# A change to a kernel

A Trainium2 kernel in Tile for eight cores. Each change is traced through the code before it is run; then its result is given, and at the end why.

## The inputs

From the reference program:

~~~python
D_MODEL = 2048
BATCH = 1
SEQ = 512
DEPTH = 1
CONV_GROUPS = 8
CONV_WIDTH = D_MODEL // 2
CONV_K = 3
SGU_GROUPS = 8
SGU_WIDTH = D_MODEL // 2
SGU_GROUP_DIM = SGU_WIDTH // SGU_GROUPS
CHUNK = 128
N_BRANCH = 2
BRANCH_WIDTH = CONV_WIDTH
D_IN = 3 * CONV_WIDTH + 2 * SGU_WIDTH + N_BRANCH * D_MODEL
N_EXPERT_GROUPS = 4
EXPERTS_PER_GROUP = 8
N_EXPERTS = N_EXPERT_GROUPS * EXPERTS_PER_GROUP
TOP_K = 2
D_EXPERT = D_MODEL // 4
MOE_BLOCK = 128
EPS = 1e-6
kernel_name = "hybrid_conv_sgu_hmoe_block"
_drawn_inputs = setup_float32
def setup_float32(seed: int = 0) -> dict:
    key = jax.random.key(0)
    ks = jax.random.split(key, 24)
    def nrm(k, shape, scale):
        return jax.random.normal(k, shape, jnp.float32) * scale
    d = D_MODEL
    return {
        "x": nrm(ks[0], (BATCH, SEQ, d), 1.0),
        "norm1_g": 1.0 + nrm(ks[1], (DEPTH, d), 0.02),
        "w_in": nrm(ks[2], (DEPTH, d, D_IN), d ** -0.5),
        "b_gate": nrm(ks[3], (DEPTH, N_BRANCH * d), 0.02),
        "conv_w": nrm(ks[4], (DEPTH, CONV_K, CONV_WIDTH), CONV_K ** -0.5),
        "ln_v_g": 1.0 + nrm(ks[5], (DEPTH, SGU_WIDTH), 0.02),
        "ln_v_b": nrm(ks[6], (DEPTH, SGU_WIDTH), 0.02),
        "sgu_w": nrm(ks[7], (DEPTH, SGU_GROUPS, CHUNK, CHUNK), CHUNK ** -0.5),
        "sgu_b": 1.0 + nrm(ks[8], (DEPTH, SGU_GROUPS, CHUNK), 0.02),
        "w_branch": nrm(ks[9], (DEPTH, N_BRANCH, BRANCH_WIDTH, d), BRANCH_WIDTH ** -0.5),
        "w_out": nrm(ks[10], (DEPTH, d, d), d ** -0.5),
        "norm2_g": 1.0 + nrm(ks[11], (DEPTH, d), 0.02),
        "router_g": nrm(ks[12], (DEPTH, d, N_EXPERT_GROUPS), d ** -0.5),
        "router_g_b": nrm(ks[13], (DEPTH, N_EXPERT_GROUPS), 0.01),
        "router_e": nrm(ks[14], (DEPTH, d, N_EXPERTS), d ** -0.5),
        "router_e_b": nrm(ks[15], (DEPTH, N_EXPERTS), 0.01),
        "w_gate": nrm(ks[16], (DEPTH, N_EXPERTS, d, D_EXPERT), d ** -0.5),
        "w_up": nrm(ks[17], (DEPTH, N_EXPERTS, d, D_EXPERT), d ** -0.5),
        "w_down": nrm(ks[18], (DEPTH, N_EXPERTS, D_EXPERT, d), D_EXPERT ** -0.5),
        "final_g": 1.0 + nrm(ks[19], (d,), 0.02),
    }
def setup_float32(seed=0):
    import zlib
    import numpy as np
    out = dict(_drawn_inputs(seed))
    spreads = {}
    factors = {'b_gate': 3.573,
     'ln_v_g': 18.981,
     'ln_v_b': 21.524,
     'sgu_b': 14.431,
     'router_g_b': 17.749,
     'router_e_b': 22.021,
     'final_g': 8.479,
     'norm2_g': 4.738}
    for name, (base, spread) in spreads.items():
        noise = np.random.default_rng([zlib.crc32(name.encode()), seed]).standard_normal(out[name].shape)
        drawn = base * np.exp(spread * noise) if base else spread * noise
        out[name] = __import__('jax').numpy.asarray(drawn.astype(out[name].dtype))
    for name, factor in factors.items():
        out[name] = (out[name] * factor).astype(out[name].dtype)
    return out
def setup_inputs():
    return {k: jnp.asarray(v).astype(jnp.bfloat16) for k, v in setup_float32(0).items()}
~~~

## The kernel

This version passes the check below. Parts that the changes do not touch are left out, as marked.

~~~python
import concourse.bass as bass
from concourse import mybir
from concourse.masks import make_identity
F32 = mybir.dt.float32
BF = mybir.dt.bfloat16
F16 = mybir.dt.float16
I32 = mybir.dt.int32
U32 = mybir.dt.uint32
AF = mybir.ActivationFunctionType
OP = mybir.AluOpType
AX = mybir.AxisListType
G = [list(range(8))]
KB = 1024
EPS = 1e-6
SC = 2.0 ** -6
ALL = ("core_a", "core_b", "hbm")
def input_shard_spec():
    return {
        "w_gate": (None, ALL, None, None),
        "w_up": (None, ALL, None, None),
        "w_down": (None, ALL, None, None),
        "w_branch": (None, None, None, ALL),
# ... lines 23 to 29 left out
def kernel(tc, ins, outs):
    nc = tc.nc
    pid = nc.partition_id()
    V, S, T, P = nc.vector, nc.scalar, nc.tensor, nc.gpsimd
    ybuf = nc.dram_tensor("ybuf", [33, 128, 256], BF)
    ZROW = 4096.0
    loads = []
    def load(out, in_, depth=3, eng=None, after=None):
        d = (eng or nc.sync).dma_start(out=out, in_=in_)
        if depth and len(loads) >= depth:
            tc.add_manual_dep(
                d.ins, loads[-depth].ins.name,
                mybir.DependencyInfo(mybir.DependencyClass.Sync, mybir.DependencyReason.DATA),
                reason="bound the loads in flight")
        if after is not None:
            tc.add_manual_dep(
                d.ins, after.ins.name,
                mybir.DependencyInfo(mybir.DependencyClass.Sync, mybir.DependencyReason.DATA),
                reason="leave the queues to the exchange")
        if depth:
            loads.append(d)
        return d
    win = ins["w_in"].rearrange("o (k p) n -> p (o k) n", p=128)
    with tc.sbuf_pool(name="big", bufs=1) as big, tc.sbuf_pool(name="cst", bufs=1) as cst, tc.psum_pool(name="psum", bufs=1) as pp:
        banks = [pp.tile([128, 512], F32, name="bank%d" % i) for i in range(8)]
        turn = {"ps": 0, "pst": 0}
        def ps():
            turn["ps"] += 1
            return banks[turn["ps"] % 6]
        def pst(dt):
            turn["pst"] += 1
            return banks[6 + turn["pst"] % 2][:, 0:256].bitcast(dt)
        def bt(name, shape, dt, off):
            return big.tile(shape, dt, name=name, offset=off)
        x_tok = bt("x_tok", [128, 4, 2048], BF, 0)
        y_all = bt("y_all", [128, 8, 2, 512], F16, 160 * KB)
        xnT = bt("xnT", [128, 16, 512], F16, 96 * KB)
        m_all = bt("m_all", [128, 8, 2, 512], F16, 112 * KB)
        def ct(name, shape, dt):
            return cst.tile(shape, dt, name=name)
        st_all = ct("st_all", [128, 8, 24], F32)
        lg_all = ct("lg_all", [128, 8, 148], F32)
# ... lines 72 to 81 left out
        xmine = bt("xmine", [128, 4, 256], BF, 92 * KB)
# ... lines 83 to 92 left out
        prt = ct("prt", [128, 148], F32)
        make_identity(nc, id32[:])
        V.tensor_copy(out=id16[:], in_=id32[:])
# ... lines 96 to 108 left out
        V.tensor_copy(out=idb[:], in_=id32[:])
# ... lines 110 to 112 left out
        xr = ins["x"].rearrange("o (t p) d -> p (o t) d", p=128)
        Y = nc.sync
# ... lines 115 to 120 left out
        for n in "uc":
            for q in range(2):
                load(wins[n][:, q * 8:(q + 1) * 8, :], win[:, q * 8:(q + 1) * 8, bass.ds(pid * 128 + offs[n], 128)])
        for r in range(2):
            Y.dma_start(out=rows[32 + 2 * r:34 + 2 * r, :],
                        in_=ins["b_gate"][0:1, bass.ds(pid * 256 + 2048 * r, 256)].rearrange("o (k p) -> (o k) p", p=128))
        Y.dma_start(out=rows[36:39, :], in_=ins["conv_w"].rearrange("o k p -> (o k) p"))
        Y.dma_start(out=wst[:], in_=ins["sgu_w"].rearrange("o g t s -> t (o g s)"))
        Y.dma_start(out=sgb[:], in_=ins["sgu_b"].rearrange("o g t -> o (g t)"))
        for n in "ab":
            for q in range(2):
                load(wins[n][:, q * 8:(q + 1) * 8, :], win[:, q * 8:(q + 1) * 8, bass.ds(pid * 128 + offs[n], 128)])
        Y.dma_start(out=lng[:], in_=ins["ln_v_g"].broadcast_to([128, 128]))
        Y.dma_start(out=lnb[:], in_=ins["ln_v_b"].broadcast_to([128, 128]))
        gw = []
        for r in range(2):
            w = bt("wing%d" % r, [128, 16, 256], BF, (64 + 8 * r) * KB)
            for q in range(2):
                load(w[:, q * 8:(q + 1) * 8, :], win[:, q * 8:(q + 1) * 8, bass.ds(pid * 256 + 5120 + 2048 * r, 256)])
            gw.append(w)
        w_br = bt("w_br", [128, 16, 256], BF, 80 * KB)
        for q in range(2):
            load(w_br[:, q * 8:(q + 1) * 8, :], ins["w_branch"][:, q].rearrange("o (k p) n -> p (o k) n", p=128))
        w_out = bt("w_out", [128, 16, 256], BF, 128 * KB)
        for q in range(2):
            load(w_out[:, q * 8:(q + 1) * 8, :], ins["w_out"].rearrange("o (k p) n -> p (o k) n", p=128)[:, q * 8:(q + 1) * 8, :])
        Y.dma_start(out=xmine[:], in_=xr[:, :, bass.ds(pid * 256, 256)])
        Y.dma_start(out=g2bc[:], in_=ins["norm2_g"][0:1, bass.ds(pid * 256, 256)].broadcast_to([128, 256]))
        Y.dma_start(out=rbias[:, 0:4], in_=ins["router_g_b"][0:1, :].broadcast_to([128, 4]))
        Y.dma_start(out=rbias[:, 4:36], in_=ins["router_e_b"][0:1, :].broadcast_to([128, 32]))
        Y.dma_start(out=rt[:, :, 0:4], in_=ins["router_g"][0, bass.ds(pid * 256, 256), :].rearrange("(k p) n -> p k n", p=128))
        Y.dma_start(out=rt[:, :, 4:36], in_=ins["router_e"][0, bass.ds(pid * 256, 256), :].rearrange("(k p) n -> p k n", p=128))
        Y.dma_start(out=fgbc[:], in_=ins["final_g"].rearrange("(o d) -> o d", o=1)[0:1, bass.ds(pid * 256, 256)].broadcast_to([128, 256]))
        if True:
            with tc.sbuf_pool(name="mix", bufs=1) as mx:
                def mt(name, shape, dt, bufs=1):
                    return mx.tile(shape, dt, name=name, tag=name, bufs=bufs)
                with tc.collective(replica_groups=G, shared_outs=[st_all[:], y_all[:], m_all[:]], sems=5) as cc:
                    V.memset(onesel[:], 1.0)
                    P.affine_select(out=onesel[:], in_=onesel[:], pattern=[[1, 8], [0, 128]], compare_op=OP.is_equal, fill=0.0, base=0, channel_multiplier=-1)
                    P.iota(tab[:], pattern=[[128, 32]], base=-1, channel_multiplier=0, allow_small_or_imprecise_dtypes=True)
                    V.memset(tab[:].rearrange("p (r l) -> p r l", l=4)[:, :, 3], 1e6)
                    def small_cols(r0, r1):
                        pt = pst(BF)
                        T.transpose(pt[:, 0:r1 - r0], rows[r0:r1, :], idb[r0:r1, r0:r1])
                        V.tensor_copy(out=cols[:, r0:r1], in_=pt[:, 0:r1 - r0])
# ... lines 167 to 170 left out
                    pv = ps()
                    def vmm(k):
                        T.matmul(pv[:], lhsT=wins["v"][:, k, :], rhs=xnT[:, k, :], start=(k == 0), stop=(k == 15))
                    for k in range(16):
                        p = pst(BF)
                        for t in range(4):
                            T.transpose(p[:, t * 128:(t + 1) * 128], x_tok[:, t, k * 128:(k + 1) * 128], idb[:])
                        V.tensor_scalar(xnT[:, k, :], p[:], cols[:, k:k + 1], None, op0=OP.mult)
                        if k >= 2:
                            vmm(k - 2)
# ... lines 181 to 185 left out
                    vmm(15)
                    def proj(w, c0=0):
                        p = ps()
                        for k in range(16):
                            T.matmul(p[:], lhsT=w[:, k, c0:c0 + 128], rhs=xnT[:, k, :], start=(k == 0), stop=(k == 15))
                        return p
                    V.tensor_reduce(out=ss[:], in_=ssc[:], axis=AX.X, op=OP.add)
                    V.tensor_scalar(ss[:], ss[:], 1.0 / 2048, EPS, op0=OP.mult, op1=OP.add)
                    P.tensor_tensor(out=ss[:], in0=ss[:], in1=nhalf[:], op=OP.pow)
                    diag = bt("diag", [128, 4, 128], F16, 144 * KB)
                    for t in range(4):
                        V.tensor_scalar(diag[:, t, :], id32[:], ss[:, t:t + 1], None, op0=OP.mult)
                    pu = proj(wins["u"])
                    prb = ps()
# ... lines 200 to 205 left out
                    V.tensor_tensor(out=tv[:], in0=pv[:], in1=rbc[:], op=OP.mult)
                    S.activation(out=gv[:], in_=tv[:], func=AF.Gelu_apprx_tanh)
                    gu = mt("gu", [128, 512], F32)
                    V.tensor_tensor(out=gu[:], in0=pu[:], in1=rbc[:], op=OP.mult)
                    S.activation(out=gu[:], in_=gu[:], func=AF.Gelu_apprx_tanh)
                    V.tensor_tensor(out=rbc2[:], in0=rbc[:], in1=rbc[:], op=OP.mult)
                    pc = proj(wins["c"])
                    pvt = pst(F16)
                    for t in range(4):
                        T.transpose(pvt[:, t * 128:(t + 1) * 128], gv[:, t * 128:(t + 1) * 128], id16[:])
                    small_cols(32, 39)
                    vt = mt("vt", [128, 4, 128], F32)
                    V.tensor_copy(out=vt[:].rearrange("p a b -> p (a b)"), in_=pvt)
                    st = mt("st", [128, 4, 6], F32)
                    for t in range(4):
                        V.bn_stats(out=st[:, t, :], in_=vt[:, t, :])
                    cc.remote_dma_broadcast_einops(st_all[:], st[:].rearrange("p a b -> p (a b)"), remote_sem=cc.sems[0], repeat="R p f -> S p R f")
                    cc.wait_inc(cc.sems[0], 16, acquire=[st_all[:]])
                    cpre = bt("cpre", [128, 512], F32, 152 * KB)
                    V.tensor_tensor(out=cpre[:], in0=pc[:], in1=rbc2[:], op=OP.mult)
# ... lines 226 to 229 left out
                    y = mt("y", [128, 2, 512], F16)
                    def send_y(r):
                        cc.remote_dma_broadcast_einops(y_all[:, :, r, :], y[:, r, :], remote_sem=cc.sems[1 + r], repeat="R p f -> S p R f")
                        cc.wait_inc(cc.sems[1 + r], 16, acquire=[y_all[:, :, r, :]])
                    pxa = proj(wins["a"])
                    xc = mt("xc", [128, 514], F32)
# ... lines 236 to 252 left out
                    V.tensor_tensor(out=vt[:], in0=vt[:], in1=lng[:].unsqueeze(1).broadcast_to([128, 4, 128]), op=OP.mult)
                    V.tensor_tensor(out=vh[:], in0=vt[:], in1=lnb[:].unsqueeze(1).broadcast_to([128, 4, 128]), op=OP.add)
                    V.scalar_tensor_tensor(y[:, 0, :], pb[:], SC, cv[:], op0=OP.mult, op1=OP.mult)
                    send_y(0)
                    gs = {}
                    def gate(d, r):
                        pg = proj(gw[r], d * 128)
                        g = bt("g%d%d" % (d, r), [128, 512], F16, (88 + 2 * d + r) * KB)
                        tg = mt("tg", [128, 512], F32, 2)
                        V.tensor_tensor(out=tg[:], in0=pg[:], in1=rbc[:], op=OP.mult)
                        S.activation(out=g[:], in_=tg[:], func=AF.Sigmoid, bias=cols[:, 32 + 2 * r + d:33 + 2 * r + d])
                        gs[d, r] = g
                    gate(0, 0)
                    pm = ps()
                    for t in range(4):
                        T.matmul(pm[:, t * 128:(t + 1) * 128], lhsT=vh[:, t, :], rhs=wsT[:], start=True, stop=False)
                        T.matmul(pm[:, t * 128:(t + 1) * 128], lhsT=ones_r[:], rhs=sgb[:], start=False, stop=True)
                    V.scalar_tensor_tensor(y[:, 1, :], pm[:], SC, gu[:], op0=OP.mult, op1=OP.mult)
                    send_y(1)
                    m = bt("m", [128, 2, 512], F16, 136 * KB)
                    for d in range(2):
                        for g in ([(0, 1), (1, 0)] if d == 0 else [(1, 1)]):
                            gate(*g)
                        tmp = []
                        for r in range(2):
                            pbr = ps()
                            for k in range(8):
                                T.matmul(pbr[:], lhsT=w_br[:, r * 8 + k, d * 128:(d + 1) * 128], rhs=y_all[:, k, r, :], start=(k == 0), stop=(k == 7))
                            tt = bt("br%d" % r, [128, 512], F32, (138 + 2 * r) * KB)
                            V.tensor_tensor(out=tt[:], in0=pbr[:], in1=gs[d, r][:], op=OP.mult)
                            tmp.append(tt)
                        V.tensor_tensor(out=m[:, d, :], in0=tmp[0][:], in1=tmp[1][:], op=OP.add)
                        cc.remote_dma_broadcast_einops(m_all[:, :, d, :], m[:, d, :], remote_sem=cc.sems[3 + d], repeat="R p f -> S p R f")
                        cc.wait_inc(cc.sems[3 + d], 16, acquire=[m_all[:, :, d, :]])
                    m_send = cc.last_trigger
                hTok = bt("hTok", [128, 8, 4, 256], BF, 160 * KB)
                with tc.collective(replica_groups=G, shared_outs=[lg_all[:], hTok[:]], sems=5) as cc:
                    V.tensor_scalar(xmine[:], xmine[:], SC, None, op0=OP.mult)
                    hg = bt("hg", [128, 4, 256], F16, 152 * KB)
                    hb = bt("hb", [128, 4, 256], BF, 154 * KB)
                    hgT = bt("hgT", [128, 2, 512], F16, 156 * KB)
                    jh = bt("jh", [128, 256], BF, 158 * KB)
                    pl = ps()
                    phs = [ps() for t in range(4)]
                    for d in range(2):
                        for t in range(4):
                            for r in range(8):
                                T.matmul(phs[t][:, 0:256], lhsT=m_all[:, r, d, t * 128:(t + 1) * 128], rhs=w_out[:, 2 * r + d, :], start=(d + r == 0), stop=(d + r == 8))
                    for t in range(4):
                        ph = phs[t]
                        V.tensor_tensor(out=h[:, t, :], in0=ph[:, 0:256], in1=xmine[:, t, :], op=OP.add)
                        V.tensor_tensor(out=hg[:, t, :], in0=h[:, t, :], in1=g2bc[:], op=OP.mult)
                        S.activation(out=jh[:], in_=h[:, t, :], func=AF.Square, accum_out=prt[:, 16 + t:17 + t])
                        pt = pst(F16)
                        for d in range(2):
                            T.transpose(pt[:, d * 128:(d + 1) * 128], hg[:, t, d * 128:(d + 1) * 128], id16[:])
                        S.copy(out=hgT[:, :, t * 128:(t + 1) * 128], in_=pt[:, 0:256].rearrange("p (d c) -> p d c", d=2))
                        V.tensor_copy(out=hb[:, t, :], in_=hg[:, t, :])
                        for d in range(2):
                            T.matmul(pl[:, t * 36:(t + 1) * 36], lhsT=hgT[:, d, t * 128:(t + 1) * 128], rhs=rt[:, d, :], start=(d == 0), stop=(d == 1))
                        if t == 3:
                            plv = pl[:, 0:144].rearrange("p (t n) -> p t n", n=36)
                            V.tensor_copy(out=prt[:, 20:148].rearrange("p (t n) -> p t n", n=32), in_=plv[:, :, 4:36])
                            S.copy(out=prt[:, 0:16].rearrange("p (t n) -> p t n", n=4), in_=plv[:, :, 0:4])
                            cc.remote_dma_broadcast_einops(lg_all[:], prt[:], remote_sem=cc.sems[0], repeat="R p f -> S p R f")
                            cc.wait_inc(cc.sems[0], 16, acquire=[lg_all[:]])
                        cc.remote_dma_broadcast_einops(hTok[:, :, t, :], hb[:, t, :], remote_sem=cc.sems[1 + t], repeat="R p f -> S p R f")
                        cc.wait_inc(cc.sems[1 + t], 16, acquire=[hTok[:, :, t, :]])
                    last_send = cc.last_trigger
        order.__exit__(None, None, None)
        wg, wu, wd = [], [], []
        for e in range(4):
            o = 48 * KB * (e % 3)
            a = bt("wg%d" % e, [128, 16, 512], BF, o)
            b = bt("wu%d" % e, [128, 16, 512], BF, o + 16 * KB)
            c = bt("wd%d" % e, [128, 4, 2048], BF, o + 32 * KB)
            for w, n in ((a, "w_gate"), (b, "w_up")):
                src = ins[n][0, e].rearrange("(k p) n -> p k n", p=128)
                for q in range(4):
                    load(w[:, q * 4:(q + 1) * 4, :], src[:, q * 4:(q + 1) * 4, :],
                         after=None if e == 0 else m_send if e == 1 and n == "w_gate" else last_send)
            src = ins["w_down"][0, e].rearrange("(k p) n -> p k n", p=128)
            for q in range(4):
                load(c[:, :, q * 512:(q + 1) * 512], src[:, :, q * 512:(q + 1) * 512], after=last_send if e else None)
            wg.append(a), wu.append(b), wd.append(c)
        fin = bt("fin", [128, 8, 4, 129], F32, 48 * KB)
        y3 = bt("y3", [128, 8, 256], BF, 168 * KB)
        with tc.sbuf_pool(name="moe", bufs=1) as mo:
            def mt(name, shape, dt, bufs=1):
                return mo.tile(shape, dt, name=name, tag=name, bufs=bufs)
            order = tc.manual_schedule(engines={mybir.EngineType.DVE, mybir.EngineType.PE})
            order.__enter__()
            lg = mt("lg", [128, 148], F32)
            lgr = lg_all[:].rearrange("p r f -> p f r")
            V.tensor_reduce(out=lg[:, 0:20], in_=lgr[:, 0:20, :], axis=AX.X, op=OP.add)
            rstd = mt("rstd", [128, 4], F32)
            V.tensor_scalar(rstd[:], lg[:, 16:20], 1.0 / 2048, EPS * SC * SC, op0=OP.mult, op1=OP.add)
            P.tensor_tensor(out=rstd[:], in0=rstd[:], in1=nhalf[:], op=OP.pow)
            V.tensor_reduce(out=lg[:, 20:148], in_=lgr[:, 20:148, :], axis=AX.X, op=OP.add)
            Lg = lg[:, 0:16].rearrange("p (t n) -> p t n", n=4)
            Le = lg[:, 20:148].rearrange("p (t n) -> p t n", n=32)
            V.tensor_tensor(out=Lg, in0=Lg, in1=rstd[:].unsqueeze(2).broadcast_to([128, 4, 4]), op=OP.mult)
            V.tensor_tensor(out=Le, in0=Le, in1=rstd[:].unsqueeze(2).broadcast_to([128, 4, 32]), op=OP.mult)
            V.tensor_tensor(out=Lg, in0=Lg, in1=rbias[:, 0:4].unsqueeze(1).broadcast_to([128, 4, 4]), op=OP.add)
            V.tensor_tensor(out=Le, in0=Le, in1=rbias[:, 4:36].unsqueeze(1).broadcast_to([128, 4, 32]), op=OP.add)
            gm = mt("gm", [128, 4], F32)
            V.tensor_reduce(out=gm[:], in_=Lg, axis=AX.X, op=OP.max)
# ... lines 360 to 379 left out
            M = mt("M", [128, 4, 32], BF)
# ... lines 381 to 393 left out
            r1 = mt("r1", [128, 4, 4], F32)
            V.tensor_tensor(out=r1[:], in0=pk[:, 0:4, bass.ds(pid * 4, 4)], in1=M[:, :, bass.ds(pid * 4, 4)], op=OP.mult)
            sel = mt("sel", [128, 4, 4, 128], BF)
            def build_sel(e):
                for t in range(4):
                    V.tensor_scalar(sel[:, e, t, :], iota128[:], r1[:, t, e:e + 1], rstd[:, t:t + 1], op0=OP.is_equal, op1=OP.mult)
# ... lines 400 to 402 left out
            build_sel(1)
            order.__exit__(None, None, None)
            with tc.collective(replica_groups=G, shared_outs=[ybuf[:]], sems=3) as cc:
                order = tc.manual_schedule(engines={mybir.EngineType.PE})
# ... lines 407 to 409 left out
                pdn = banks[6:8]
                xs, srs = {}, {}
                def select(e):
                    rn = T.value_load(cnti[0:1, e:e + 1], min_val=1, max_val=128)
                    sr = T.shape_register(e)
                    T.move_shape([sr], [[(1, rn)]])
                    srs[e] = sr
                    xs[e] = bt("xsel%d" % e, [128, 16, 128], BF, (144 + 4 * (e % 2)) * KB)
                    for q in range(4):
                        for k4 in range(4):
                            k = q * 4 + k4
                            for t in range(4):
                                T.matmul(psel[q][:, k4, :].shape_from_register(sr), lhsT=hTok[:, k // 2, t, (k % 2) * 128:(k % 2 + 1) * 128],
                                         rhs=sel[:, e, t, :].shape_from_register(sr), start=(t == 0), stop=(t == 3))
                        (V.tensor_copy if q % 2 else S.copy)(out=xs[e][:, q * 4:(q + 1) * 4, :], in_=psel[q])
                hTs = {}
                def gate_up(e):
                    sr = srs[e]
                    for w, p in ((wg, pgu[0]), (wu, pgu[1])):
                        for j in range(4):
                            for k in range(16):
                                T.matmul(p[:, j, :].shape_from_register(sr), lhsT=w[e][:, k, j * 128:(j + 1) * 128],
                                         rhs=xs[e][:, k, :].shape_from_register(sr), start=(k == 0), stop=(k == 15))
                    sg = mt("sg", [128, 4, 128], BF)
                    hTs[e] = mt("hT", [128, 4, 128], BF, 2)
                    S.activation(out=sg[:], in_=pgu[0], func=AF.Silu)
                    V.tensor_tensor(out=hTs[e][:], in0=pgu[1], in1=sg[:], op=OP.mult)
                def down(e):
                    ye = bt("ye%d" % e, [128, 4, 512], BF, (152 if e < 2 else 160) * KB + 4 * KB * (e % 2))
                    for n in range(4):
                        p = pdn[n % 2]
                        for j in range(4):
                            T.matmul(p[:], lhsT=hTs[e][:, j, :], rhs=wd[e][:, j, n * 512:(n + 1) * 512], start=(j == 0), stop=(j == 3))
                        if n % 2:
                            V.tensor_scalar(ye[:, n, :], p[:], ws[:, e:e + 1], None, op0=OP.mult)
                        else:
                            S.activation(out=ye[:, n, :], in_=p[:], func=AF.Copy, scale=ws[:, e:e + 1])
                    src = ye[:].rearrange("p a (b c) -> p (a b) c", c=256)
                    if e < 3:
                        dst = ybuf[0:32].rearrange("(r l) p c -> r l p c", l=4)[:, e]
                        cc.remote_dma_broadcast_einops(dst, src, remote_sem=cc.sems[e], rearrange="R p S c -> S R p c")
                        cc.wait_inc(cc.sems[e], 16, acquire=[dst])
                    else:
                        cc.remote_dma_broadcast_einops(y3[:], src, remote_sem=cc.sems[0], rearrange="R p S c -> S p R c")
                        cc.wait_inc(cc.sems[0], 16, acquire=[y3[:]])
                select(0)
                gwt = mt("gwt", [128, 4], F32)
                w1 = mt("w1", [128, 4], F32)
                w2 = mt("w2", [128, 4], F32)
                S.activation(out=ex[:], in_=ex[:], func=AF.Exp)
                V.tensor_reduce(out=gwt[:], in_=ex[:], axis=AX.X, op=OP.add)
                V.reciprocal(out=gwt[:], in_=gwt[:])
                V.tensor_tensor(out=w2[:], in0=top[:, :, 1], in1=top[:, :, 0], op=OP.subtract)
                S.activation(out=w2[:], in_=w2[:], func=AF.Exp)
                V.tensor_scalar(w1[:], w2[:], 1.0, None, op0=OP.add)
                V.reciprocal(out=w1[:], in_=w1[:])
                V.scalar_tensor_tensor(w1[:], w1[:], SC, gwt[:], op0=OP.mult, op1=OP.mult)
                V.reciprocal(out=gwt[:], in_=rstd[:])
                V.tensor_tensor(out=w1[:], in0=w1[:], in1=gwt[:], op=OP.mult)
                V.tensor_tensor(out=w2[:], in0=w2[:], in1=w1[:], op=OP.mult)
                W = mt("W", [128, 4, 4], F32)
                W2 = mt("W2", [128, 4, 4], F32)
                Wb = mt("Wb", [128, 4, 4], BF)
                own = bass.ds(pid * 4, 4)
                V.tensor_tensor(out=W[:], in0=Mj[0][:, :, own], in1=w1[:].unsqueeze(2).broadcast_to([128, 4, 4]), op=OP.mult)
                V.tensor_tensor(out=W2[:], in0=Mj[1][:, :, own], in1=w2[:].unsqueeze(2).broadcast_to([128, 4, 4]), op=OP.mult)
                V.tensor_tensor(out=Wb[:], in0=W[:], in1=W2[:], op=OP.add)
                for e in (2, 3):
                    build_sel(e)
                select(1)
                gate_up(0)
                pw = banks[6][:, 0:4]
                for e in range(4):
                    for t in range(4):
                        T.matmul(pw[:, e:e + 1], lhsT=sel[:, e, t, :], rhs=Wb[:, t, e:e + 1], start=(t == 0), stop=(t == 3))
                ws = mt("ws", [128, 4], F32)
                V.tensor_copy(out=ws[:], in_=pw)
                down(0)
                select(2)
                gate_up(1)
                down(1)
                select(3)
                rowi = mt("rowi", [128, 4, 2], U32)
                tm = mt("tm", [128, 4, 32], F32)
                ro = mt("ro", [128, 4], F32)
                hi = mt("hi", [128, 4], F32)
                zt = mt("zt", [128, 256], BF)
                P.memset(zt[:], 0.0)
                P.dma_start(out=ybuf[32], in_=zt[:])
                for j in range(2):
                    V.tensor_tensor(out=tm[:], in0=Mj[j][:], in1=rk[:, 0:4, :], op=OP.mult)
                    V.tensor_reduce(out=ro[:], in_=tm[:], axis=AX.X, op=OP.add)
                    V.tensor_scalar(hi[:], ro[:], 128.5, 1e6, op0=OP.is_ge, op1=OP.mult)
                    V.tensor_tensor(out=ro[:], in0=ro[:], in1=hi[:], op=OP.add)
                    V.tensor_tensor(out=tm[:], in0=Mj[j][:], in1=tab[:].unsqueeze(1).broadcast_to([128, 4, 32]), op=OP.mult)
                    V.tensor_reduce(out=hi[:], in_=tm[:], axis=AX.X, op=OP.add)
                    V.tensor_tensor(out=ro[:], in0=ro[:], in1=hi[:], op=OP.add)
                    V.tensor_scalar(rowi[:, :, j], ro[:], ZROW, None, op0=OP.min)
                r3 = mt("r3", [128, 4, 8], F16)
                wave3 = lambda a: a.rearrange("p t (r l) -> p t r l", l=4)[:, :, :, 3]
                V.tensor_tensor(out=r3[:], in0=wave3(rk[:, 0:4, :]), in1=wave3(M[:]), op=OP.mult)
                pr = banks[6][:, 0:256].bitcast(F16)
                for t in range(4):
                    T.transpose(pr[0:8, t * 128:(t + 1) * 128], r3[:, t, :], id16[:])
                rT = mt("rT", [8, 512], F16)
                V.tensor_copy(out=rT[:], in_=pr[0:8, :])
                oneh = bt("oneh", [128, 8, 512], BF, 152 * KB)
                gate_up(2)
                for r in range(8):
                    p = banks[r % 4]
                    T.matmul(p[:], lhsT=onesel[:, r, :], rhs=rT[:], start=True, stop=True)
                    V.tensor_scalar(oneh[:, r, :], p[:], iotap[:, 0:1], None, op0=OP.is_equal)
                down(2)
                order.__exit__(None, None, None)
            with tc.collective(replica_groups=G, shared_outs=[y3[:], fin[:]], sems=5) as cc:
                order = tc.manual_schedule(engines={mybir.EngineType.PE})
                order.__enter__()
                gate_up(3)
                gt = [[bt("gt%d%d" % (t, j), [128, 256], BF, 172 * KB + 512 * (2 * t + j)) for j in range(2)] for t in range(4)]
                yrows = ybuf[:].rearrange("a p f -> (a p) f")
                for t in range(4):
                    for j in range(2):
                        P.indirect_dma_start(out=gt[t][j][:], out_offset=None, in_=yrows,
                                             in_offset=bass.IndirectOffsetOnAxis(ap=rowi[:, t, j:j + 1], axis=0))
                        V.tensor_tensor(out=h[:, t, :], in0=h[:, t, :], in1=gt[t][j][:], op=OP.add)
                down(3)
                fout = bt("fout", [128, 4, 129], F32, 90 * KB)
                jk = mt("jk", [128, 256], BF)
                sq = mt("sq", [128, 4], F32)
                rs = mt("rs", [128, 4], F32)
                o = bt("o", [128, 4, 8, 256], BF, 72 * KB)
                orr = outs[0].rearrange("o (t p) d -> p (o t) d", p=128)
                for t in range(4):
                    p = banks[t]
                    for r in range(8):
                        T.matmul(p[:, 0:256], lhsT=oneh[:, r, t * 128:(t + 1) * 128], rhs=y3[:, r, :], start=(r == 0), stop=(r == 7))
                    V.tensor_tensor(out=h[:, t, :], in0=p[:, 0:256], in1=h[:, t, :], op=OP.add)
                    S.activation(out=jk[:], in_=h[:, t, :], func=AF.Square, accum_out=fout[:, t, 128:129])
                    V.tensor_tensor(out=fout[:, t, 0:128].bitcast(BF), in0=h[:, t, :], in1=fgbc[:], op=OP.mult)
                    cc.remote_dma_broadcast_einops(fin[:, :, t, :], fout[:, t, :], remote_sem=cc.sems[1 + t], repeat="R p f -> S p R f")
                    cc.wait_inc(cc.sems[1 + t], 16, acquire=[fin[:, :, t, :]])
                order.__exit__(None, None, None)
                for t in range(4):
                    V.tensor_reduce(out=sq[:, t:t + 1], in_=fin[:, :, t, 128], axis=AX.X, op=OP.add)
                    V.tensor_scalar(sq[:, t:t + 1], sq[:, t:t + 1], 1.0 / 2048, EPS * SC * SC, op0=OP.mult, op1=OP.add)
                    S.activation(out=sq[:, t:t + 1], in_=sq[:, t:t + 1], func=AF.Sqrt)
                    V.reciprocal(out=rs[:, t:t + 1], in_=sq[:, t:t + 1])
                    V.tensor_scalar(o[:, t], fin[:, :, t, 0:128].bitcast(BF), rs[:, t:t + 1], None, op0=OP.mult)
                    nc.sync.dma_start(out=orr[:, t, :], in_=o[:, t].rearrange("p r c -> p (r c)"))
~~~

## The check

Each version is built for the chip and then run in the instruction-level simulator with its race detector on. The run must end, and the outputs must be finite and agree with the reference within bounds. A version can fail by a data race, a semaphore race, a deadlock, NaN or inf, wrong values, a read of memory that it has not written, or a refusal by the build. The simulator fills memory that was never written with NaN and refuses most reads of bytes that still belong to an earlier tile. Tile gives a tile its slot at its first write; tiles of one tag take their slots in the order in which the code first writes them, while other ready work may be reordered; a deadlock over slots is found when the kernel is built.

## Change 1, to the kernel above

~~~diff
--- before.py
+++ after.py
@@ -144,7 +144,6 @@
         w_out = bt("w_out", [128, 16, 256], BF, 128 * KB)
         for q in range(2):
             load(w_out[:, q * 8:(q + 1) * 8, :], ins["w_out"].rearrange("o (k p) n -> p (o k) n", p=128)[:, q * 8:(q + 1) * 8, :])
-        Y.dma_start(out=xmine[:], in_=xr[:, :, bass.ds(pid * 256, 256)])
         Y.dma_start(out=g2bc[:], in_=ins["norm2_g"][0:1, bass.ds(pid * 256, 256)].broadcast_to([128, 256]))
         Y.dma_start(out=rbias[:, 0:4], in_=ins["router_g_b"][0:1, :].broadcast_to([128, 4]))
         Y.dma_start(out=rbias[:, 4:36], in_=ins["router_e_b"][0:1, :].broadcast_to([128, 32]))
@@ -155,7 +154,7 @@
             with tc.sbuf_pool(name="mix", bufs=1) as mx:
                 def mt(name, shape, dt, bufs=1):
                     return mx.tile(shape, dt, name=name, tag=name, bufs=bufs)
-                with tc.collective(replica_groups=G, shared_outs=[st_all[:], y_all[:], m_all[:]], sems=5) as cc:
+                with tc.collective(replica_groups=G, shared_outs=[st_all[:], y_all[:], m_all[:]], sems=6) as cc:
                     V.memset(onesel[:], 1.0)
                     P.affine_select(out=onesel[:], in_=onesel[:], pattern=[[1, 8], [0, 128]], compare_op=OP.is_equal, fill=0.0, base=0, channel_multiplier=-1)
                     P.iota(tab[:], pattern=[[128, 32]], base=-1, channel_multiplier=0, allow_small_or_imprecise_dtypes=True)
@@ -209,6 +208,7 @@
                     V.tensor_tensor(out=gu[:], in0=pu[:], in1=rbc[:], op=OP.mult)
                     S.activation(out=gu[:], in_=gu[:], func=AF.Gelu_apprx_tanh)
                     V.tensor_tensor(out=rbc2[:], in0=rbc[:], in1=rbc[:], op=OP.mult)
+                    V.tensor_scalar(xmine[:], x_tok[:, :, bass.ds(pid * 256, 256)], SC, None, op0=OP.mult)
                     pc = proj(wins["c"])
                     pvt = pst(F16)
                     for t in range(4):
@@ -270,54 +270,75 @@
                     V.scalar_tensor_tensor(y[:, 1, :], pm[:], SC, gu[:], op0=OP.mult, op1=OP.mult)
                     send_y(1)
                     m = bt("m", [128, 2, 512], F16, 136 * KB)
-                    for d in range(2):
-                        for g in ([(0, 1), (1, 0)] if d == 0 else [(1, 1)]):
-                            gate(*g)
+                    def branch(d, c0, c1, sem):
                         tmp = []
                         for r in range(2):
                             pbr = ps()
                             for k in range(8):
-                                T.matmul(pbr[:], lhsT=w_br[:, r * 8 + k, d * 128:(d + 1) * 128], rhs=y_all[:, k, r, :], start=(k == 0), stop=(k == 7))
-                            tt = bt("br%d" % r, [128, 512], F32, (138 + 2 * r) * KB)
-                            V.tensor_tensor(out=tt[:], in0=pbr[:], in1=gs[d, r][:], op=OP.mult)
+                                T.matmul(pbr[:, 0:c1 - c0], lhsT=w_br[:, r * 8 + k, d * 128:(d + 1) * 128], rhs=y_all[:, k, r, c0:c1], start=(k == 0), stop=(k == 7))
+                            tt = bt("br%d%d" % (r, c1 - c0), [128, c1 - c0], F32, (138 + 2 * r) * KB)
+                            V.tensor_tensor(out=tt[:], in0=pbr[:, 0:c1 - c0], in1=gs[d, r][:, c0:c1], op=OP.mult)
                             tmp.append(tt)
-                        V.tensor_tensor(out=m[:, d, :], in0=tmp[0][:], in1=tmp[1][:], op=OP.add)
-                        cc.remote_dma_broadcast_einops(m_all[:, :, d, :], m[:, d, :], remote_sem=cc.sems[3 + d], repeat="R p f -> S p R f")
-                        cc.wait_inc(cc.sems[3 + d], 16, acquire=[m_all[:, :, d, :]])
+                        V.tensor_tensor(out=m[:, d, c0:c1], in0=tmp[0][:], in1=tmp[1][:], op=OP.add)
+                        cc.remote_dma_broadcast_einops(m_all[:, :, d, c0:c1], m[:, d, c0:c1], remote_sem=sem, repeat="R p f -> S p R f")
+                        cc.wait_inc(sem, 16, acquire=[m_all[:, :, d, c0:c1]])
+                    gate(0, 1)
+                    gate(1, 0)
+                    branch(0, 0, 512, cc.sems[3])
+                    gate(1, 1)
+                    branch(1, 0, 256, cc.sems[4])
+                    branch(1, 256, 512, cc.sems[5])
                     m_send = cc.last_trigger
                 hTok = bt("hTok", [128, 8, 4, 256], BF, 160 * KB)
-                with tc.collective(replica_groups=G, shared_outs=[lg_all[:], hTok[:]], sems=5) as cc:
-                    V.tensor_scalar(xmine[:], xmine[:], SC, None, op0=OP.mult)
+                with tc.collective(replica_groups=G, shared_outs=[lg_all[:], hTok[:]], sems=3) as cc:
                     hg = bt("hg", [128, 4, 256], F16, 152 * KB)
                     hb = bt("hb", [128, 4, 256], BF, 154 * KB)
                     hgT = bt("hgT", [128, 2, 512], F16, 156 * KB)
                     jh = bt("jh", [128, 256], BF, 158 * KB)
                     pl = ps()
                     phs = [ps() for t in range(4)]
-                    for d in range(2):
-                        for t in range(4):
-                            for r in range(8):
-                                T.matmul(phs[t][:, 0:256], lhsT=m_all[:, r, d, t * 128:(t + 1) * 128], rhs=w_out[:, 2 * r + d, :], start=(d + r == 0), stop=(d + r == 8))
-                    for t in range(4):
-                        ph = phs[t]
-                        V.tensor_tensor(out=h[:, t, :], in0=ph[:, 0:256], in1=xmine[:, t, :], op=OP.add)
+                    def hmm(d, t):
+                        for r in range(8):
+                            T.matmul(phs[t][:, 0:256], lhsT=m_all[:, r, d, t * 128:(t + 1) * 128], rhs=w_out[:, 2 * r + d, :], start=(d + r == 0), stop=(d + r == 8))
+                    def residual(t):
+                        V.tensor_tensor(out=h[:, t, :], in0=phs[t][:, 0:256], in1=xmine[:, t, :], op=OP.add)
                         V.tensor_tensor(out=hg[:, t, :], in0=h[:, t, :], in1=g2bc[:], op=OP.mult)
                         S.activation(out=jh[:], in_=h[:, t, :], func=AF.Square, accum_out=prt[:, 16 + t:17 + t])
+                    def flip(t):
                         pt = pst(F16)
                         for d in range(2):
                             T.transpose(pt[:, d * 128:(d + 1) * 128], hg[:, t, d * 128:(d + 1) * 128], id16[:])
                         S.copy(out=hgT[:, :, t * 128:(t + 1) * 128], in_=pt[:, 0:256].rearrange("p (d c) -> p d c", d=2))
-                        V.tensor_copy(out=hb[:, t, :], in_=hg[:, t, :])
+                    def logits(t):
                         for d in range(2):
                             T.matmul(pl[:, t * 36:(t + 1) * 36], lhsT=hgT[:, d, t * 128:(t + 1) * 128], rhs=rt[:, d, :], start=(d == 0), stop=(d == 1))
-                        if t == 3:
-                            plv = pl[:, 0:144].rearrange("p (t n) -> p t n", n=36)
-                            V.tensor_copy(out=prt[:, 20:148].rearrange("p (t n) -> p t n", n=32), in_=plv[:, :, 4:36])
-                            S.copy(out=prt[:, 0:16].rearrange("p (t n) -> p t n", n=4), in_=plv[:, :, 0:4])
-                            cc.remote_dma_broadcast_einops(lg_all[:], prt[:], remote_sem=cc.sems[0], repeat="R p f -> S p R f")
-                            cc.wait_inc(cc.sems[0], 16, acquire=[lg_all[:]])
-                        cc.remote_dma_broadcast_einops(hTok[:, :, t, :], hb[:, t, :], remote_sem=cc.sems[1 + t], repeat="R p f -> S p R f")
-                        cc.wait_inc(cc.sems[1 + t], 16, acquire=[hTok[:, :, t, :]])
+                    for t in range(4):
+                        hmm(0, t)
+                    hmm(1, 0)
+                    residual(0)
+                    hmm(1, 1)
+                    residual(1)
+                    flip(0)
+                    hmm(1, 2)
+                    residual(2)
+                    flip(1)
+                    logits(0)
+                    hmm(1, 3)
+                    residual(3)
+                    flip(2)
+                    logits(1)
+                    flip(3)
+                    logits(2)
+                    logits(3)
+                    plv = pl[:, 0:144].rearrange("p (t n) -> p t n", n=36)
+                    V.tensor_copy(out=prt[:, 20:148].rearrange("p (t n) -> p t n", n=32), in_=plv[:, :, 4:36])
+                    S.copy(out=prt[:, 0:16].rearrange("p (t n) -> p t n", n=4), in_=plv[:, :, 0:4])
+                    cc.remote_dma_broadcast_einops(lg_all[:], prt[:], remote_sem=cc.sems[0], repeat="R p f -> S p R f")
+                    cc.wait_inc(cc.sems[0], 16, acquire=[lg_all[:]])
+                    for t in range(0, 4, 2):
+                        V.tensor_copy(out=hb[:, t:t + 2, :], in_=hg[:, t:t + 2, :])
+                        cc.remote_dma_broadcast_einops(hTok[:, :, t:t + 2, :], hb[:, t:t + 2, :], remote_sem=cc.sems[1 + t // 2], repeat="R p t f -> S p R t f")
+                        cc.wait_inc(cc.sems[1 + t // 2], 16, acquire=[hTok[:, :, t:t + 2, :]])
                     last_send = cc.last_trigger
         order.__exit__(None, None, None)
         wg, wu, wd = [], [], []
@@ -328,15 +349,15 @@
             c = bt("wd%d" % e, [128, 4, 2048], BF, o + 32 * KB)
             for w, n in ((a, "w_gate"), (b, "w_up")):
                 src = ins[n][0, e].rearrange("(k p) n -> p k n", p=128)
-                for q in range(4):
-                    load(w[:, q * 4:(q + 1) * 4, :], src[:, q * 4:(q + 1) * 4, :],
+                for q in range(8):
+                    load(w[:, q * 2:(q + 1) * 2, :], src[:, q * 2:(q + 1) * 2, :], depth=4,
                          after=None if e == 0 else m_send if e == 1 and n == "w_gate" else last_send)
             src = ins["w_down"][0, e].rearrange("(k p) n -> p k n", p=128)
             for q in range(4):
                 load(c[:, :, q * 512:(q + 1) * 512], src[:, :, q * 512:(q + 1) * 512], after=last_send if e else None)
             wg.append(a), wu.append(b), wd.append(c)
         fin = bt("fin", [128, 8, 4, 129], F32, 48 * KB)
-        y3 = bt("y3", [128, 8, 256], BF, 168 * KB)
+        y3 = bt("y3", [128, 8, 256], BF, 65 * KB)
         with tc.sbuf_pool(name="moe", bufs=1) as mo:
             def mt(name, shape, dt, bufs=1):
                 return mo.tile(shape, dt, name=name, tag=name, bufs=bufs)
@@ -414,7 +435,7 @@
                     sr = T.shape_register(e)
                     T.move_shape([sr], [[(1, rn)]])
                     srs[e] = sr
-                    xs[e] = bt("xsel%d" % e, [128, 16, 128], BF, (144 + 4 * (e % 2)) * KB)
+                    xs[e] = bt("xsel%d" % e, [128, 16, 128], BF, (144 + 4 * e) * KB)
                     for q in range(4):
                         for k4 in range(4):
                             k = q * 4 + k4
@@ -435,7 +456,7 @@
                     S.activation(out=sg[:], in_=pgu[0], func=AF.Silu)
                     V.tensor_tensor(out=hTs[e][:], in0=pgu[1], in1=sg[:], op=OP.mult)
                 def down(e):
-                    ye = bt("ye%d" % e, [128, 4, 512], BF, (152 if e < 2 else 160) * KB + 4 * KB * (e % 2))
+                    ye = bt("ye%d" % e, [128, 4, 512], BF, (160 + 4 * (e % 2)) * KB)
                     for n in range(4):
                         p = pdn[n % 2]
                         for j in range(4):
@@ -484,11 +505,9 @@
                         T.matmul(pw[:, e:e + 1], lhsT=sel[:, e, t, :], rhs=Wb[:, t, e:e + 1], start=(t == 0), stop=(t == 3))
                 ws = mt("ws", [128, 4], F32)
                 V.tensor_copy(out=ws[:], in_=pw)
+                select(2)
+                select(3)
                 down(0)
-                select(2)
-                gate_up(1)
-                down(1)
-                select(3)
                 rowi = mt("rowi", [128, 4, 2], U32)
                 tm = mt("tm", [128, 4, 32], F32)
                 ro = mt("ro", [128, 4], F32)
@@ -513,19 +532,21 @@
                     T.transpose(pr[0:8, t * 128:(t + 1) * 128], r3[:, t, :], id16[:])
                 rT = mt("rT", [8, 512], F16)
                 V.tensor_copy(out=rT[:], in_=pr[0:8, :])
-                oneh = bt("oneh", [128, 8, 512], BF, 152 * KB)
-                gate_up(2)
+                oneh = bt("oneh", [128, 8, 512], BF, 168 * KB)
                 for r in range(8):
                     p = banks[r % 4]
                     T.matmul(p[:], lhsT=onesel[:, r, :], rhs=rT[:], start=True, stop=True)
                     V.tensor_scalar(oneh[:, r, :], p[:], iotap[:, 0:1], None, op0=OP.is_equal)
+                gate_up(1)
+                down(1)
+                gate_up(2)
                 down(2)
                 order.__exit__(None, None, None)
             with tc.collective(replica_groups=G, shared_outs=[y3[:], fin[:]], sems=5) as cc:
                 order = tc.manual_schedule(engines={mybir.EngineType.PE})
                 order.__enter__()
                 gate_up(3)
-                gt = [[bt("gt%d%d" % (t, j), [128, 256], BF, 172 * KB + 512 * (2 * t + j)) for j in range(2)] for t in range(4)]
+                gt = [[bt("gt%d%d" % (t, j), [128, 256], BF, 88 * KB + 512 * (2 * t + j)) for j in range(2)] for t in range(4)]
                 yrows = ybuf[:].rearrange("a p f -> (a p) f")
                 for t in range(4):
                     for j in range(2):
@@ -533,7 +554,7 @@
                                              in_offset=bass.IndirectOffsetOnAxis(ap=rowi[:, t, j:j + 1], axis=0))
                         V.tensor_tensor(out=h[:, t, :], in0=h[:, t, :], in1=gt[t][j][:], op=OP.add)
                 down(3)
-                fout = bt("fout", [128, 4, 129], F32, 90 * KB)
+                fout = bt("fout", [128, 4, 129], F32, 92 * KB)
                 jk = mt("jk", [128, 256], BF)
                 sq = mt("sq", [128, 4], F32)
                 rs = mt("rs", [128, 4], F32)
~~~

### Trace

1. The diff, hunk by hunk.
 - The DMA load of `xmine` goes.
 - The first collective has `sems=6`.
 - `xmine` is now written by a Vector scale of `x_tok[:, :, bass.ds(pid * 256, 256)]`.
 - `branch(d, c0, c1, sem)` replaces the loop over d; d=1 is sent in two halves on sems 4 and 5. The tiles `br%d%d` sit at 138 and 140 KB.
 - The second collective has `sems=3`; `hmm`, `residual`, `flip` and `logits` are interleaved, and `hTok` goes out in two pairs of t.
 - `w_gate` and `w_up` load in 8 pieces with `depth=4`.
 - `y3` moves to 65 KB, `xsel` to 144+4e KB, `ye` to 160+4(e%2) KB, `oneh` to 168 KB, `gt` to 88 KB, `fout` to 92 KB.
 - `select(2)` and `select(3)` move before `down(0)`; the `oneh` matmuls move before `gate_up(1)`.

2. `xmine`. The old code loaded `xr[:, :, pid*256...]` in bf16 and multiplied it in place by SC = 2^-6. The new line reads the same columns from `x_tok`. The lines that fill `x_tok` are left out; its transposes use it as [p, t, d], the layout of `xr`. Scaling by a power of two gives the same bf16 result. Could `x_tok` already belong to another tile at 0 KB? `wg0` takes 0 to 16 KB, but its loads come later in the program, so its slot waits for this read too. A register offset on a Vector input already occurs in `pk[:, 0:4, bass.ds(pid * 4, 4)]`. `xmine` takes 92 to 94 KB; `g11` ends at 92 KB. The only reader is `residual`, which comes later. Both operands are SBUF bf16.

3. `branch`. Calls are (0, 0, 512, sem 3), (1, 0, 256, sem 4), (1, 256, 512, sem 5). Indices 0 to 5 fit `sems=6`, and each has one send and one `wait_inc(sem, 16)`. Every `gs[d, r]` exists first: `gate(0, 0)` earlier, (0,1) and (1,0) before the first call, (1,1) before the second.
 Does the second half overwrite `br0256` early? The first half's add into `m[:, 1, 0:256]` precedes it in program order and reads the earlier contents, so Tile orders the reuse. `br0512` ends at 140 KB, `br1512` at 142 KB. The matmul groups open with `k == 0`, close with `k == 7`, and each has its own bank from `ps()`. The send takes [128,256] to [128,8,256] under the same einops pattern.

4. `hmm`. `start=(d + r == 0)` holds only at d=0, r=0, and `stop` at 8 only at d=1, r=7. The order is `hmm(0, 0..3)`, then `hmm(1, t)` apart. Each `phs[t]` has its own bank: `pl` plus four from a ring of six are five distinct banks. Matmuls for other t put their start in other banks, so no open group loses its bits.
 Within `pl`, `logits(t)` issues a start and a stop back to back; groups 0 to 3 use columns 0:36 up to 108:144. The Trainium skill's PSUM page says a start clears bits over the whole bank and keeps the data, so finished groups survive.
 For d=1, t=0 and 1 read tokens 0 to 255, acquired on sem 4; t=2 and 3 read 256 to 511, on sem 5.

5. The interleaving. PE: hmm(1,1), flip(0), hmm(1,2), flip(1), logits(0), hmm(1,3), flip(2), logits(1), flip(3), logits(2), logits(3). Vector: residual 0, 1, 2, 3. Each `flip(t)` follows its residual and each `logits(t)` its flip, so program order has no backward dependency to make a cycle. The `pst` banks alternate, and the scalar copy of flip(0) is traced before flip(2) reuses its bank. `prt` is complete before its send: 16:20 from the squares, 20:148 and 0:16 from `plv`.

6. The `hTok` pairs. t=0 uses sem 1 and t=2 uses sem 2, with sem 0 for `lg_all`; `sems=3` suffices. The source is [128,2,256], the destination [128,8,2,256], matching "R p t f -> S p R t f". `hb[:, t:t+2]` is written just before each send. All four t are acquired.

7. Weight loads. q=0 covers rows 0:2, q=7 covers 14:16: all 16. `loads[-4]` is an earlier DMA, so the dependency points backwards. `wg3` needs `gate_up(0)`, and `wd3` needs `down(0)`; neither waits on a later load, since `down(0)` now additionally needs only `select(2)` and `select(3)`, which read `hTok` and `sel`.

8. The region 144 to 176 KB. xsel0 to xsel3 take 144 to 160 KB, over `hg`, `hb`, `hgT` and `jh`, whose accessors all precede. `ye0`/`ye2` take 160 to 164, `ye1`/`ye3` 164 to 168, `oneh` (8*512*2 = 8 KB) 168 to 176.
 All but `xsel` lie over `hTok`, 160 to 176. Its last readers are the matmuls of `select(3)`; those are now traced before `down(0)` and `oneh`. PE order is select(0), select(1), gate_up(0), pw, select(2), select(3), down(0). `hTok` is therefore free at the first write of `ye0`.
 `ye2` reuses `ye0`'s bytes while `ye0` is a remote source. Its first write comes after that DMA read in the program, so it waits for the release. In the earlier version `oneh` at 152 KB covered the sent `ye0` and `ye1` inside the same collective, which needs the same kind of release.

9. Shape registers and banks. `T.shape_register(e)` uses a distinct e, so 1, 2 and 3 live together do not replace one another. `pw` is copied to `ws` before `down(0)` takes `banks[6]`; `pr` comes after `down(0)`, and its copy to `rT` precedes `down(1)`. The `oneh` matmuls write `banks[0]` to `banks[3]`. The psel and pgu lines are left out, but all selects are traced before and each copy out of `psel` comes first.
 Could stale columns above `rn` turn into NaN? The six `ps()` banks received full 512-column fp32 outputs in the first collective; the shifted ring still covers all six. The values are finite, and unselected rows get a zero `ws`. `hT` has 2 buffers; the pairs gate_up(e), down(e) never hold more than two.

10. The region 48 to 96 KB at the end. `fin` is 8*4*129*4 = 16512 bytes, ending at 65664; `y3` starts at 66560 and ends at 69 KB. `o` is 72 to 88, `gt` 88 to 92, `fout` 92 KB plus 2064 bytes, below 96. None overlap one another.
 They cover `wg1`, `wu1` and `wd1`, last read by `gate_up(1)` and `down(1)`, both inside the third collective. Can a peer write `y3` while `wu1` is still being read? `y3` is in `shared_outs` of the fourth collective, exactly as `fin` is over `wg1`; its space must be released before the ready signal. `wg3`, `wu3` and `wd3` stay at 0 to 48 KB, so `gate_up(3)` and `down(3)` are undisturbed. `oneh` and `y3` are still held when the final matmuls read them.

11. Weighing. No semaphore is shared, no start clears an open group, and no operand is new in kind. The riskiest access is `ye0` and `oneh` written over `hTok`; the moved `select(3)` before `down(0)` closes it. Next is remote `y3` over `wu1`, closed by `shared_outs=[y3[:], fin[:]]`. The remaining doubt lies in left-out lines. The forecast is a pass.

Verdict before the run: it passes the check (chance of passing: 83 in 100).

### Result

The version passed the check.

## Why change 1 passed

A near version deadlocked:

~~~text
concourse.bass_interp.DeadlockException: Deadlock detected!
Tile ye0_1262 (needed by I-1267, InstActivation from kernel.py::467) is waiting for a slot of tag 'offset=163840 bytes=4096 bufs=1 align_bytes=32' of pool 'big' (bufs=1); live tiles on the bytes of that tag's free slots: hTok_634.
Tile wd3_820 (needed by I-837, InstDMACopy from kernel.py::38) is waiting for a slot of tag 'offset=32768 bytes=16384 bufs=1 align_bytes=32' of pool 'big' (bufs=1); all of that tag's slots are held by wd0_751.
If the tiles on a line above must be live at the same time, raise bufs= for their tag or give some of them another tag.
[cut]
~~~

From that version to this one:

~~~diff
--- before.py
+++ after.py
@@ -506,7 +506,7 @@
                 ws = mt("ws", [128, 4], F32)
                 V.tensor_copy(out=ws[:], in_=pw)
-                down(0)
                 select(2)
                 select(3)
+                down(0)
                 rowi = mt("rowi", [128, 4, 2], U32)
                 tm = mt("tm", [128, 4, 32], F32)
~~~

The riskiest spot is the byte range 160 to 176 KB. `hTok` is placed at `160 * KB` and is [128, 8, 4, 256] in BF, 16 KB per partition. The change moves `ye` to `(160 + 4 * (e % 2)) * KB` and `oneh` to `168 * KB`, all inside it. Every `select(e)` reads `hTok`, so its last reader is in `select(3)`.

Here `select(2)` and `select(3)` stand before `down(0)`, so `hTok` has no reader left when `ye0` is first written.

The near version differs only in calling `down(0)` first. Its message shows `ye0_1262` waiting at offset 163840, which is 160 KB, with `hTok_634` live there. The tensor engine's order is held by `tc.manual_schedule(engines={mybir.EngineType.PE})`, so the later selects did not pass the `down(0)` matmuls; those need `ye0` to drain their two banks `pdn`. The second line follows: `wd3_820` needs offset 32768, held by `wd0_751`, which `down(0)` reads.

The rule, from the message and the stated slot behaviour: a tile gets its slot at its first write, and only when earlier tiles on those bytes are released. In the passing kernel before the change, `ye0` and `ye1` sat at 152 to 160 KB, clear of `hTok`, and `ye2` came after `select(3)`.

The trace in hindsight. The forecast was right. Step 8 decided it: it gave the PE order and named `select(3)` before `down(0)` as what frees `hTok`. Step 8's "All but `xsel` lie over `hTok`, 160 to 176" holds too: recounted, `ye` takes 160 to 168 KB and `oneh` 168 to 176 KB. The sums for `fin` (16512 bytes, end 65664) and `y3` (66560) recount correctly. Step 9 on the psel and pgu banks and step 2 on who fills `x_tok` rested on left-out lines; step 8's release of `ye0` and step 10's of `wu1` before a peer's write leaned partly on how the builder treats the source of a send and shared outputs. The pass settles these for the simulator; the chip was not run.

To carry over. When a tile is moved onto the bytes of another in a kernel with a manually ordered tensor queue, check that the old tile's last reader is issued before the matmuls whose results the new tile must drain.
